# A change to a kernel

A Trainium2 kernel in raw Bass for eight cores. Each change is traced through the code before it is run; then its result is given, and at the end why.

## The inputs

From the reference program:

~~~python
D_MODEL = 1024
BATCH = 8
SEQ = 4096
DEPTH = 1
HEAD_DIM = 64
MIX_WIDTH = D_MODEL
ATTN_WIDTH = MIX_WIDTH // 2
SGU_WIDTH = MIX_WIDTH - ATTN_WIDTH
N_Q_HEADS = ATTN_WIDTH // HEAD_DIM
N_KV_HEADS = 2
Q_PER_KV = N_Q_HEADS // N_KV_HEADS
KV_WIDTH = N_KV_HEADS * HEAD_DIM
N_SGU_HEADS = 8
SGU_HEAD_DIM = SGU_WIDTH // N_SGU_HEADS
WINDOW = 128
BLOCK = 128
CHUNK = 128
NORM_EPS = 1e-5
NEG_INF = -1e30
SPLIT_SIZES = (ATTN_WIDTH, KV_WIDTH, KV_WIDTH, ATTN_WIDTH, SGU_WIDTH, SGU_WIDTH, SGU_WIDTH)
IN_WIDTH = sum(SPLIT_SIZES)
kernel_name = "hybrid_swa_sink_gmlp_parallel_heads"
def setup_inputs(seed: int = 0) -> dict:
    key = jax.random.key(seed)
    ks = jax.random.split(key, 12)
    f32 = jnp.float32
    x = jax.random.normal(ks[0], (BATCH, SEQ, D_MODEL), f32)
    norm_g = 1.0 + 0.02 * jax.random.normal(ks[1], (DEPTH, D_MODEL), f32)
    w_in = jax.random.normal(ks[2], (DEPTH, D_MODEL, IN_WIDTH), f32) * D_MODEL ** -0.5
    b_in = 0.02 * jax.random.normal(ks[3], (DEPTH, IN_WIDTH), f32)
    attn_sinks = 0.5 * jax.random.normal(ks[4], (DEPTH, N_Q_HEADS), f32)
    sgu_ln_g = 1.0 + 0.02 * jax.random.normal(ks[5], (DEPTH, SGU_WIDTH), f32)
    sgu_ln_b = 0.02 * jax.random.normal(ks[6], (DEPTH, SGU_WIDTH), f32)
    sgu_w = jax.random.normal(ks[7], (DEPTH, N_SGU_HEADS, CHUNK, CHUNK), f32) * CHUNK ** -0.5
    sgu_b = 1.0 + 0.02 * jax.random.normal(ks[8], (DEPTH, N_SGU_HEADS, CHUNK), f32)
    w_out = jax.random.normal(ks[9], (DEPTH, MIX_WIDTH, D_MODEL), f32) * MIX_WIDTH ** -0.5
    b_out = 0.02 * jax.random.normal(ks[10], (DEPTH, D_MODEL), f32)
    final_norm_g = 1.0 + 0.02 * jax.random.normal(ks[11], (D_MODEL,), f32)
    return {"x": x, "norm_g": norm_g, "w_in": w_in, "b_in": b_in,
            "attn_sinks": attn_sinks, "sgu_ln_g": sgu_ln_g, "sgu_ln_b": sgu_ln_b,
            "sgu_w": sgu_w, "sgu_b": sgu_b, "w_out": w_out, "b_out": b_out,
            "final_norm_g": final_norm_g}
~~~

## The kernel

This version passes the check below. Parts that the changes do not touch are left out, as marked.

~~~python
from contextlib import ExitStack
import numpy as np
import ml_dtypes
import concourse.bass as bass
import concourse.mybir as mybir
from concourse.bass_utils import run_bass_kernel_spmd
F32 = mybir.dt.float32
BF16 = mybir.dt.bfloat16
AF = mybir.ActivationFunctionType
ALU = mybir.AluOpType
D = 1024
T = 4096
NCORES = 8
NT = T // 128
NS = T // 512
INW = 2816
EPS = 1e-5
NCB = 22
CB_Q, CB_K, CB_V, CB_U, CB_VS, CB_ZS, CB_ZA = 0, 4, 5, 6, 10, 14, 18
FM = [0, 1, 2, 3, 4, 6, 7, 8, 9, 14, 15, 16, 17, 18, 19, 20, 21]
PA_G, PA_BIAS, PA_ID, PA_W = 0, 8, 25, 89
PB_SINK, PB_LNB, PB_LNG, PB_BV, PB_MZ, PB_MT, PB_MC, PB_W = 0, 4, 8, 12, 140, 204, 236, 300
PH_GELU, PH_SILU, PH_EXP = 0, 1, 2
PH_FUNC = (AF.Gelu, AF.Silu, AF.Exp)
LAT = 0.10
LAT_PE = 0.18
LAT_DMA = 1.6
DMA_US_PER_KB = 1.024 / 310.0
TABLE_US = 1.5
MODE_US = 0.10
class Bank:
    def __init__(self, cls, size=1):
        self.cls, self.size = cls, size
        self.at = None
        self.users = []
        self.left = 0
class Op:
    __slots__ = ("alts", "deps", "alloc", "uses", "prio", "phase", "gate", "mode", "dsem", "kb", "n", "left", "outs",
                 "eng", "fn", "fin", "index", "dval", "nready", "final", "after", "port")
    def __init__(self):
        self.outs = []
        self.fin = None
        self.final = False
class Graph:
    def __init__(self):
        self.ops = []
        self.lw = {}
        self.rd = {}
    def op(self, eng, fn, reads=(), writes=(), cost=0.1, prio=0.0, alloc=(), uses=(), phase=None, gate=None, mode=None,
           dsem=None, kb=0, final=False, after=(), port=False):
        o = Op()
        o.port = port
        o.alts = eng if isinstance(eng, dict) else {eng: (cost, fn)}
        deps = {}
        for k in reads:
            if k in self.lw:
                deps[id(self.lw[k])] = self.lw[k]
        for k in writes:
            if k in self.lw:
                deps[id(self.lw[k])] = self.lw[k]
            for r in self.rd.get(k, ()):
                deps[id(r)] = r
        for b in uses:
            w = b.users[0]
            deps[id(w)] = w
        o.deps = list(deps.values())
        o.after = tuple(after)
        o.alloc, o.uses = tuple(alloc), tuple(uses)
        for b in o.alloc:
            b.users.append(o)
        for b in o.uses:
            b.users.append(o)
        o.prio, o.phase, o.gate, o.mode, o.dsem, o.kb = prio, phase, gate, mode, dsem, kb
        o.n = len(self.ops)
        o.final = final
        for k in reads:
            self.rd.setdefault(k, []).append(o)
        for k in writes:
            self.lw[k] = o
            self.rd[k] = []
        self.ops.append(o)
        return o
class Scheduler:
    ENGS = ("pe", "act", "dve", "pool", "sp")
    CAPS = {"S": 4, "V": 2, "P": 4}
    PLACES = {"S": (0,), "V": (4, 6), "P": (6, 7, 5, 4)}
    def __init__(self, graph, warm, warmed):
        self.g, self.warm, self.warmed = graph, warm, warmed
    def run(self):
# ... lines 90 to 96 left out
        free = {e: 0.0 for e in self.ENGS}
# ... lines 98 to 109 left out
        dma_free = [0.0]
        mode = [None]
        port = [0.0]
        def now_ready(o):
            t = 0.0
            for d in o.deps:
                e = d.eng
                lat = 0.0 if (e == "pe" and "pe" in o.alts) else LAT_PE if e == "pe" else LAT
                t = max(t, d.fin + lat)
            o.nready = t
            for e in o.alts:
                avail[e].append(o)
        def pick_banks(o):
            t, got, taken = 0.0, [], set()
            for b in o.alloc:
                if used[b.cls] + b.size + sum(x.size for x, _ in got if x.cls == b.cls) > self.CAPS[b.cls]:
                    return None
                best = None
                for pref, i in enumerate(self.PLACES[b.cls]):
                    cells = range(i, i + b.size)
                    if any(bank_owner[c] is not None or c in taken for c in cells):
                        continue
                    ti = max(bank_t[c] for c in cells)
                    key = (max(ti, free["pe"]), pref)
                    if best is None or key < best[0]:
                        best = (key, i, ti)
                if best is None:
                    return None
                got.append((b, best[1]))
                taken.update(range(best[1], best[1] + b.size))
                t = max(t, best[2])
            return t, got
# ... lines 142 to 145 left out
        while done < len(ops):
            best = None
            cp = phases[cur[0]] if cur[0] < len(phases) else 1 << 30
            for e in self.ENGS:
                eb = None
                for o in avail[e]:
                    if o.phase is not None and o.phase > cp:
                        continue
                    if o.gate is not None and o.gate > cp:
                        nxt = phases[cur[0] + 1] if cur[0] + 1 < len(phases) else None
                        if not (o.gate == nxt and phase_left[cp] <= 1):
                            continue
                    banks = None
                    est = max(free[e], o.nready)
                    if o.alloc:
                        r = pick_banks(o)
                        if r is None:
                            continue
                        est, banks = max(est, r[0]), r[1]
                    if e == "pool" and o.dsem is None and o.alts[e][0] > 0.3 or e == "dve" and o.port:
                        est = max(est, port[0])
                    if len(o.alts) > 1:
                        mine = est + o.alts[e][0]
                        if any(max(free[x], o.nready) + c < mine - 1e-9 for x, (c, _) in o.alts.items() if x != e):
                            continue
                    key = (est, o.prio, o.n)
                    if eb is None or key[0] < eb[0][0] - 0.02 or (key[0] < eb[0][0] + 0.02 and key[1:] < eb[0][1:]):
                        eb = (key, o, e, banks)
                if eb is not None and (best is None or eb[0][0] < best[0][0]):
                    best = eb
            if best is None:
                raise RuntimeError("scheduler stuck at %d of %d" % (done, len(ops)))
            (est, _, _), o, e, banks = best
            cost, fn = o.alts[e]
            for x in o.alts:
                avail[x].remove(o)
            if e == "pe":
                if mode[0] != o.mode:
                    cost += MODE_US
                mode[0] = o.mode
            o.eng, o.fn = e, fn
            free[e] = est + cost
            if e == "pool" and o.dsem is None and cost > 0.3 or e == "dve" and o.port:
                port[0] = est + cost
            if o.dsem is not None:
                start = max(dma_free[0], est + cost + 0.5)
                dma_free[0] = start + o.kb * DMA_US_PER_KB
                o.fin = dma_free[0] + LAT_DMA
            else:
                o.fin = est + cost
            order[e].append(o)
            if banks:
                for b, i in banks:
                    b.at = i
                    used[b.cls] += b.size
# ... lines 201 to 231 left out
def emit(nc, order, eng_sem):
# ... lines 233 to 245 left out
        items = []
# ... lines 247 to 263 left out
    for e in merged:
        for o in merged[e]:
            if o.final:
                finals[id(o.dsem)] = (o.dsem, max(o.dval, finals.get(id(o.dsem), (None, 0))[1]))
    def run(engine, items):
        for fn, waits, inc in items:
            for sem, val in waits:
                engine.wait_ge(sem, val)
            fn(engine).then_inc(inc[0], inc[1])
    def sync(e):
        run(e, progs["sp"])
        for sem, val in finals.values():
            e.wait_ge(sem, val)
# ... lines 277 to 282 left out
def build_program():
    nc = bass.Bass("TRN2", target_bir_lowering=False)
    def din(name, shape, dt=F32):
        return nc.dram_tensor(name, list(shape), dt, kind="ExternalInput").ap()
    x_d = din("x", [T, D])
# ... lines 288 to 296 left out
    out_d = nc.dram_tensor("out", [T, D], F32, kind="ExternalOutput").ap()
    with ExitStack() as es:
        def sb(name, shape, dt):
            return es.enter_context(nc.sbuf_tensor(name, list(shape), dt))
        def sem(name):
            return es.enter_context(nc.semaphore(name))
        w_fm = sb("w_fm", [128, 17, 8, 128], BF16)
        w_vs = sb("w_vs", [128, 8, 512], BF16)
        w_v = sb("w_v", [128, 8, 128], BF16)
        w_out = sb("w_out_bf", [128, 8, D], BF16)
        xa = sb("xa", [128, 4, D], F32)
        xe = sb("xe", [128, 4, D], F32)
        xn = sb("xn", [128, 4, D], BF16)
        xT = sb("xT", [128, 2, 8, 512], BF16)
        qT = sb("qT", [128, 2, 4, 512], BF16)
        kT = sb("kT", [128, 12, 128], BF16)
        v_r = sb("v_r", [128, 12, 128], BF16)
        zaT = sb("zaT", [128, 4, 512], BF16)
        uT = sb("uT", [128, 4, 512], BF16)
        zsT = sb("zsT", [128, 4, 512], BF16)
        vs_f = sb("vs_f", [128, 3, 512], F32)
        vln = sb("vln", [128, 4, 512], BF16)
        PT = sb("PT", [128, 2, 2, 768], BF16)
        msk = sb("msk", [128, 2, 768], BF16)
        LR = sb("LR", [128, 2, 512], F32)
        mixT = sb("mixT", [128, 2, 8, 512], BF16)
        sgt = sb("sgt", [128, 2, 512], F32)
        junk = sb("junk", [128, D], BF16)
        ones64 = sb("ones64", [128, 64], BF16)
        esink = sb("esink", [128, 4], F32)
        bvs = sb("bvs_sb", [128, 512], F32)
        WT = sb("WT_bf", [128, 8, 128], BF16)
        Cmat = sb("Cmat", [128, 4, 128], F32)
        pa = sb("pack_a_sb", [128, PA_W], F32)
        pb = sb("pack_b_sb", [128, PB_W], F32)
# ... lines 332 to 335 left out
        mz, mt, mc = (pb[:, a:b].bitcast(BF16) for a, b in ((PB_MZ, PB_MT), (PB_MT, PB_MC), (PB_MC, PB_W)))
        bout = sb("bout_sb", [128, D], F32)
        gf = sb("gf_sb", [128, D], F32)
        nh = sb("neghalf", [128, 4], F32)
        dmy = sb("dmy", [128, 2], F32)
        st_ss = sb("st_ss", [128, 2, 4], F32)
        st_ms = sb("st_ms", [128, 2, 4], F32)
        st_rs = sb("st_rs", [128, 2, 4], F32)
        st_bn = sb("st_bn", [128, 3, 6], F32)
        st_mv = sb("st_mv", [128, 3, 2], F32)
        st_ve = sb("st_ve", [128, 3], F32)
        st_lr = sb("st_lr", [128, 3], F32)
        st_fs = sb("st_fs", [128, 4], F32)
        st_fm = sb("st_fm", [128, 4], F32)
        st_fr = sb("st_fr", [128, 4], F32)
        pp = es.enter_context(nc.psum_tensor("pp", [128, 8, 512], F32))
        def bank(h):
            return pp[:, h.at, :]
        def banks(h):
            return pp[:, h.at:h.at + h.size, :]
        eng_sem = {e: sem("s_" + e) for e in ("pe", "act", "dve", "pool")}
        d_xa = [sem(f"d_xa{i}") for i in range(4)]
        d_xe = [sem(f"d_xe{i}") for i in range(4)]
        d_st = [sem(f"d_st{i}") for i in range(4)]
        d_wo = [sem(f"d_wo{i}") for i in range(8)]
        d_ac = [sem(f"d_ac{i}") for i in range(4)]
        d_tr = [sem(f"d_tr{i}") for i in range(4)]
        G = Graph()
        d_once = []
        def load_const(key, dst, src, eng="act", kb=64, prio=0.0, after=()):
            s = sem(f"d_c{len(d_once)}")
            d_once.append(s)
            G.op(eng, lambda e: e.dma_start(out=dst, in_=src), writes=[key] if isinstance(key, str) else key, cost=0.5,
                 dsem=s, kb=kb, prio=prio, after=after)
        def warm(func):
            return lambda e: e.activation(out=dmy[:, 1:2], in_=dmy[:, 0:1], func=func)
        def load_xa(st, tt):
            after = [w_op[13 + 2 * tt]] if st == 1 else ()
            G.op("sp", lambda e: e.dma_start(out=xa[:, tt, :], in_=x_d[(4 * st + tt) * 128:(4 * st + tt + 1) * 128, :]),
                 writes=[("xa", tt)], cost=0.5, dsem=d_xa[tt], kb=512, prio=st - 1.5 + 0.01 * tt, after=after)
        for tt in range(4):
# ... lines 377 to 390 left out
            o = G.op("sp", lambda e: e.dma_start(out=stage, in_=win_d[cb]), writes=key, cost=0.5, dsem=s, kb=512,
                     prio=-1.4 + 0.01 * cb, after=[w_op[cb - 1]] if cb else ())
# ... lines 393 to 403 left out
        def square_x(st, tt):
            par = st % 2
            G.op("act", lambda e: e.activation(out=junk[:], in_=xa[:, tt, :], func=AF.Square, accum_out=st_ss[:, par, tt:tt + 1]),
                 reads=[("xa", tt)], writes=["junk", ("ss", par, tt)], cost=1.25, prio=(st - 1.0 if st > 1 else -2.0) + 0.01 * tt + 0.05)
        def rstd_x(st, tts):
            par = st % 2
            a, b = tts[0], tts[-1] + 1
            G.op("pool", lambda e: e.tensor_scalar(out=st_ms[:, par, a:b], in0=st_ss[:, par, a:b], scalar1=1.0 / D, scalar2=EPS,
                                                   op0=ALU.mult, op1=ALU.add),
                 reads=[("ss", par, t) for t in tts], writes=[("ms", par, t) for t in tts], cost=0.19, prio=st - 1.0 if st > 1 else -2.0)
            G.op("pool", lambda e: e.tensor_tensor(out=st_rs[:, par, a:b], in0=st_ms[:, par, a:b], in1=nh[:, 0:b - a], op=ALU.pow),
                 reads=[("ms", par, t) for t in tts] + ["nh"], writes=[("rs", par, t) for t in tts], cost=0.57, prio=st - 1.0 if st > 1 else -2.0)
        def scale_x(st, tt):
            par = st % 2
            fa = lambda e: e.activation(out=xn[:, tt % 4, :], in_=xa[:, tt, :], func=AF.Copy, scale=st_rs[:, par, tt:tt + 1])
            fd = lambda e: e.tensor_scalar(out=xn[:, tt % 4, :], in0=xa[:, tt, :], scalar1=st_rs[:, par, tt:tt + 1], scalar2=None,
                                           op0=ALU.mult)
            G.op({"act": (1.16, fa), "dve": (0.75, fd)}, None, reads=[("xa", tt), ("rs", par, tt)], writes=[("xn", tt % 4)],
                 prio=(st - 0.9 if st > 1 else -2.0) + 0.01 * tt, port=True)
            if st + 1 < NS:
                load_xa(st + 1, tt)
        def transpose_x(st, tt):
            xb = st % 2
            if st > 1:
                G.op("sp", lambda e: e.dma_start_transpose(out=xT[:, xb, :, tt * 128:(tt + 1) * 128], in_=xn[:, tt % 4, :]),
                     reads=[("xn", tt % 4)], writes=[("xT", xb, tt)], cost=0.5, dsem=d_tr[tt], kb=400, prio=st - 0.8 + 0.04 * tt)
                return
            h = Bank("P")
            def tr(e):
                pt = bank(h).bitcast(BF16).rearrange("p (c t) -> p c t", c=8)
                for c in range(8):
                    ins = e.transpose(pt[:, c, :], xn[:, tt % 4, c * 128:(c + 1) * 128], ident)
                return ins
            G.op("pe", tr, reads=[("xn", tt % 4), "c_ident"], cost=0.47, alloc=[h], prio=st - 0.8 + 0.04 * tt, mode="full")
            out = xT[:, xb, :, tt * 128:(tt + 1) * 128]
            def ps(h=h):
                return bank(h).bitcast(BF16).rearrange("p (c t) -> p c t", c=8)
            G.op({"dve": (0.68, lambda e: e.tensor_copy(out=out, in_=ps())), "act": (1.06, lambda e: e.activation(out=out, in_=ps(), func=AF.Copy))},
                 None, uses=[h], writes=[("xT", xb, tt)], prio=st - 0.79 + 0.04 * tt)
        def fm_group(st, cb, dst, key, func, prio):
            h = Bank("P")
            xb = st % 2
            def mm(e):
                for k in range(8):
                    ins = e.matmul(bank(h), lhsT=w_fm[:, FM.index(cb), k, :], rhs=xT[:, xb, k, :], start=(k == 0), stop=(k == 7))
                return ins
# ... lines 450 to 467 left out
            def mmv(e):
                for tt in range(4):
                    for k in range(8):
                        ins = e.matmul(bank(h)[:, tt * 128:(tt + 1) * 128], lhsT=xT[:, xb, k, tt * 128:(tt + 1) * 128],
                                       rhs=w_v[:, k, :], start=(k == 0), stop=(k == 7))
                return ins
            G.op("pe", mmv, reads=[("xT", xb, t) for t in range(4)] + [("w", CB_V)], cost=1.79, alloc=[h], prio=v0 + 0.3, mode="full")
            def vsrc(lo, a, b):
                return bank(h).rearrange("p (a c) -> p a c", a=4)[lo:lo + 64, a:b, :]
            def vop(lo, a, b, slot):
                G.op("dve", lambda e: e.tensor_tensor(out=v_r[lo:lo + 64, slot:slot + b - a, :], in0=vsrc(lo, a, b),
                                                      in1=bv_bc[lo:lo + 64].unsqueeze(1).to_broadcast([64, b - a, 128]), op=ALU.add),
                     uses=[h], reads=["c_bv"], writes=[("v", lo, slot + i) for i in range(b - a)], cost=0.15 + 0.134 * (b - a), prio=v0 + 0.3)
# ... lines 481 to 486 left out
        def vs_first(hs):
            for c in range(4):
                def mmvs(e, c=c):
                    for tt in range(4):
                        for k in range(8):
                            ins = e.matmul(bank(hs[tt])[:, c * 128:(c + 1) * 128], lhsT=xT[:, 0, k, tt * 128:(tt + 1) * 128],
                                           rhs=w_vs[:, k, c * 128:(c + 1) * 128], start=(k == 0), stop=(k == 7))
                    return ins
                G.op("pe", mmvs, reads=[("xT", 0, t) for t in range(4)] + [("w", CB_VS + c)],
                     writes=[("vs0", t) for t in range(4)], cost=1.8, alloc=hs if c == 0 else (),
                     uses=() if c == 0 else hs, prio=-0.38 + 0.02 * c, mode="full")
        def vs_tile(st, tt, h=None):
            xb, vb = st % 2, (4 * st + tt) % 3
            v0 = st - 0.38 + 0.02 * tt
            if h is None:
                h = Bank("P")
                def mmvs(e):
                    for k in range(8):
                        ins = e.matmul(bank(h), lhsT=xT[:, xb, k, tt * 128:(tt + 1) * 128], rhs=w_vs[:, k, :], start=(k == 0),
                                       stop=(k == 7))
                    return ins
                G.op("pe", mmvs, reads=[("xT", xb, tt)] + [("w", CB_VS + c) for c in range(4)], cost=1.73,
                     alloc=[h], prio=v0, mode="full")
            G.op("dve", lambda e: e.tensor_tensor(out=vs_f[:, vb, :], in0=bank(h), in1=bvs[:], op=ALU.add), uses=[h],
                 reads=([("vs0", tt)] if st == 0 else []) + ["c_bvs"], writes=[("vs_f", vb)], cost=0.68, prio=v0 - 0.3)
            G.op("act", lambda e: e.activation(out=vs_f[:, vb, :], in_=vs_f[:, vb, :], func=AF.Gelu), writes=[("vs_f", vb)],
                 cost=0.6, prio=v0 - 0.3, phase=3 * st + PH_GELU)
            G.op("dve", lambda e: e.bn_stats(out=st_bn[:, vb, :], in_=vs_f[:, vb, :]), reads=[("vs_f", vb)], writes=[("bn", vb)],
                 cost=0.69, prio=v0)
            G.op("dve", lambda e: e.bn_aggr(out=st_mv[:, vb, :], in_=st_bn[:, vb, :]), reads=[("bn", vb)], writes=[("mv", vb)],
                 cost=0.18, prio=v0)
            G.op("pool", lambda e: e.tensor_scalar(out=st_ve[:, vb:vb + 1], in0=st_mv[:, vb, 1:2], scalar1=1.0, scalar2=EPS,
                                                   op0=ALU.mult, op1=ALU.add),
                 reads=[("mv", vb)], writes=[("ve", vb)], cost=0.19, prio=v0)
            G.op("pool", lambda e: e.tensor_tensor(out=st_lr[:, vb:vb + 1], in0=st_ve[:, vb:vb + 1], in1=nh[:, 0:1], op=ALU.pow),
                 reads=[("ve", vb), "nh"], writes=[("lr", vb)], cost=0.57, prio=v0)
            G.op("dve", lambda e: e.tensor_scalar(out=vln[:, tt, :], in0=vs_f[:, vb, :], scalar1=st_mv[:, vb, 0:1],
                                                  scalar2=st_lr[:, vb:vb + 1], op0=ALU.subtract, op1=ALU.mult),
                 reads=[("vs_f", vb), ("mv", vb), ("lr", vb)], writes=[("vln", tt)], cost=0.55, prio=v0 + 0.1, port=True)
        def gelu_part(st):
            for c in range(4):
                fm_group(st, CB_U + c, uT[:, c, :], ("uT", c), AF.Gelu, st - 0.46 + 0.02 * c)
            hs = [Bank("P") if st == 0 else None for _ in range(4)]
            if st == 0:
                vs_first(hs)
            for tt in range(4):
                vs_tile(st, tt, hs[tt])
        def silu_part(st):
            for c in range(4):
                fm_group(st, CB_ZS + c, zsT[:, c, :], ("zsT", c), AF.Silu, st - 0.22 + 0.02 * c)
            for c in range(4):
                fm_group(st, CB_ZA + c, zaT[:, c, :], ("zaT", c), AF.Silu, st - 0.14 + 0.02 * c)
        def mix_part(st):
            mb = st % 2
            for jj in range(4):
                h = Bank("P")
                def mmg(e, jj=jj, h=h):
                    for pc in range(4):
                        for hh in range(2):
                            hd = 2 * jj + hh
                            ins = e.matmul(bank(h)[hh * 64:(hh + 1) * 64, pc * 128:(pc + 1) * 128],
                                           lhsT=vln[:, pc, hd * 64:(hd + 1) * 64], rhs=WT[:, hd, :], start=True, stop=True)
                    return ins
                v0 = st - 0.12 + 0.01 * jj
                G.op("pe", mmg, reads=[("vln", pc) for pc in range(4)] + ["WT"], cost=0.45, alloc=[h], prio=v0 - 5, mode="col")
                sb_ = jj % 2
                G.op("pool", lambda e, jj=jj: e.tensor_tensor(out=uT[:, jj, :], in0=uT[:, jj, :], in1=zsT[:, jj, :], op=ALU.mult),
                     reads=[("uT", jj), ("zsT", jj)], writes=[("uT", jj)], cost=1.27, prio=v0)
                G.op("dve", lambda e, jj=jj, h=h, sb_=sb_: e.scalar_tensor_tensor(
                    out=sgt[:, sb_, :].rearrange("p (c t) -> p c t", c=4), in0=bank(h).rearrange("p (c t) -> p c t", c=4),
                    scalar=lng[:, jj:jj + 1], in1=Cmat[:, jj, :].unsqueeze(1).to_broadcast([128, 4, 128]), op0=ALU.mult, op1=ALU.add),
                    uses=[h], reads=["c_lng", ("Cmat", jj)], writes=[("sgt", sb_)], cost=0.745, prio=v0 - 0.5)
                fn = lambda e, jj=jj, sb_=sb_: e.tensor_tensor(out=mixT[:, mb, 4 + jj, :], in0=sgt[:, sb_, :], in1=uT[:, jj, :], op=ALU.mult)
                G.op({"dve": (0.70, fn), "pool": (1.16, fn)}, None, reads=[("sgt", sb_), ("uT", jj)],
                     writes=[("mixS", mb, jj), ("mst", 2 * mb), ("mst", 2 * mb + 1)], prio=v0, port=True)
        def attention(st, j):
            n = 4 * st + j
            qb, mb = st % 2, st % 2
            ph = 3 * st + PH_EXP
            v0 = st + 0.1 * j
            p2 = n % 2
            first = n == 0
            s0, s1, s2 = ((n - 1) % 12, n % 12, (n + 1) % 12)
            S = Bank("S", 4)
            def mms(e):
                sv = banks(S)
                for q0, cs in ((0, (0, 3)), (1, (3, 4))):
                    for g in range(2):
                        gs = slice(g * 64, (g + 1) * 64)
                        for r, slot in ((0, s1), (1, s0)):
                            if first and r == 1:
                                continue
                            ins = e.matmul(sv[r * 64:(r + 1) * 64, 2 * g + q0, 0:128 * (cs[1] - cs[0])], lhsT=kT[gs, slot, r * 64:(r + 1) * 64],
# ... lines 580 to 593 left out
                def ex(e):
                    e.activation(out=PT[0:64, p2, :, 0:384], in_=banks(S)[0:64, 0::2, 0:384], func=AF.Exp, scale=0.125)
                    e.activation(out=PT[0:64, p2, :, 384:512], in_=banks(S)[0:64, 1::2, 0:128], func=AF.Exp, scale=0.125)
                    return e.activation(out=PT[64:128, p2, :, 512:768], in_=banks(S)[64:128, 1::2, 128:384], func=AF.Exp, scale=0.125)
                def mk(e):
                    e.tensor_tensor(out=PT[0:64, p2, :, 0:512], in0=PT[0:64, p2, :, 0:512], in1=msk[0:64, :, 0:512], op=ALU.mult)
                    return e.tensor_tensor(out=PT[64:128, p2, :, 512:768], in0=PT[64:128, p2, :, 512:768], in1=msk[64:128, :, 512:768], op=ALU.mult)
            else:
                def ex(e):
                    return e.activation(out=PT[:, p2, :, :].rearrange("p g (b c) -> p (g b) c", b=2), in_=banks(S)[:, :, 0:384], func=AF.Exp, scale=0.125)
                def mk(e):
                    return e.tensor_tensor(out=PT[:, p2, :, :], in0=PT[:, p2, :, :], in1=msk[:], op=ALU.mult)
            G.op("act", ex, uses=[S], writes=[("PT", p2)], cost=2.0 if first else 1.47, prio=v0 - 0.5, phase=ph)
            G.op("dve", mk, reads=["msk"], writes=[("PT", p2)], cost=0.96, prio=v0 - 0.5, port=True)
            V = Bank("V", 2)
            def mmpv(e):
# ... lines 610 to 627 left out
                return ins
            vkeys = [("v", 0, s1), ("v", 64, s2), ("v", 64, s1)] + ([] if first else [("v", 0, s0)])
            G.op("pe", mmpv, reads=[("PT", p2)] + vkeys + ["ones64"],
                 cost=0.80, alloc=[V], prio=v0 - 11, mode="col")
            lb = n % 2
            def lnop(e):
                for c in range(4):
                    ins = e.activation(out=LR[:, lb, c * 128:(c + 1) * 128].rearrange("p (h q) -> p h q", h=2),
                                       in_=banks(V)[:, :, 256 + c * 64:320 + c * 64], func=AF.Ln, bias=esink[:, c:c + 1])
                return ins
            G.op("act", lnop, uses=[V], reads=["esink"], writes=[("LR", lb)], cost=1.25, prio=v0 - 0.6, phase=ph)
            G.op("act", lambda e: e.activation(out=LR[:, lb, :], in_=LR[:, lb, :], func=AF.Exp, scale=-1.0), reads=[("LR", lb)],
                 writes=[("LR", lb)], cost=0.63, prio=v0 - 0.6, phase=ph)
            G.op("pool", lambda e: e.tensor_tensor(out=LR[:, lb, :].rearrange("p (c q) -> p c q", c=4),
                                                   in0=LR[:, lb, :].rearrange("p (c q) -> p c q", c=4),
                                                   in1=zaT[:, :, j * 128:(j + 1) * 128], op=ALU.mult),
                 reads=[("LR", lb)] + [("zaT", c) for c in range(4)], writes=[("LR", lb)], cost=1.15, prio=v0 - 0.5)
            G.op("dve", lambda e: e.tensor_tensor(out=mixT[:, mb, 0:4, j * 128:(j + 1) * 128].rearrange("p c (h q) -> p c h q", h=2),
                                                  in0=banks(V)[:, :, 0:256].rearrange("p h (c q) -> p c h q", c=4),
                                                  in1=LR[:, lb, :].rearrange("p (c h q) -> p c h q", c=4, h=2), op=ALU.mult),
                 uses=[V], reads=[("LR", lb)], writes=[("mixA", mb, j), ("mst", 2 * mb), ("mst", 2 * mb + 1)], cost=0.69, prio=v0 - 0.6)
        def load_xe(n):
            s = n % 4
            st = n // 4
            G.op("sp", lambda e: e.dma_start(out=xe[:, s, :], in_=x_d[n * 128:(n + 1) * 128, :]), writes=[("xe", s, 0), ("xe", s, 1)],
                 cost=0.5, dsem=d_xe[s], kb=512, prio=st + 0.2 + 0.1 * s)
            G.op("pool", lambda e: e.dma_start(out=xe[:, s, :], in_=bout[:], accum_op=ALU.add), reads=["c_bout"],
                 writes=[("xe", s, 0), ("xe", s, 1)], cost=0.8, dsem=d_ac[s], kb=700, prio=st + 0.4 + 0.1 * s)
        def out_tile(n):
            st, tt, s = n // 4, n % 4, n % 4
            mb = st % 2
            v0 = st + 1.0 + 0.12 * tt
            if st == NS - 1:
                v0 = st + 0.3 + 0.1 * tt
            for hf in range(2):
                h = Bank("P")
                def mmo(e, hf=hf, h=h):
                    for ec in range(8):
                        ins = e.matmul(bank(h), lhsT=mixT[:, mb, ec, tt * 128:(tt + 1) * 128], rhs=w_out[:, ec, hf * 512:(hf + 1) * 512],
                                       start=(ec == 0), stop=(ec == 7))
                    return ins
                G.op("pe", mmo, reads=[("mixA", mb, tt)] + [("mixS", mb, jj) for jj in range(4)] + [("w_out", k) for k in range(8)],
                     cost=1.73, alloc=[h], prio=v0 + 0.05 * hf, mode="full")
                G.op("dve", lambda e, hf=hf, h=h: e.tensor_tensor(out=xe[:, s, hf * 512:(hf + 1) * 512], in0=bank(h),
                                                                  in1=xe[:, s, hf * 512:(hf + 1) * 512], op=ALU.add),
                     uses=[h], writes=[("xe", s, hf)], cost=0.68, prio=v0 - 0.5)
            G.op("act", lambda e: e.activation(out=junk[:], in_=xe[:, s, :], func=AF.Square, accum_out=st_fs[:, s:s + 1]),
                 reads=[("xe", s, 0), ("xe", s, 1)], writes=["junk", ("fs", s)], cost=1.25, prio=v0)
            G.op("pool", lambda e: e.tensor_scalar(out=st_fm[:, s:s + 1], in0=st_fs[:, s:s + 1], scalar1=1.0 / D, scalar2=EPS,
                                                   op0=ALU.mult, op1=ALU.add), reads=[("fs", s)], writes=[("fm", s)], cost=0.19, prio=v0)
            G.op("pool", lambda e: e.tensor_tensor(out=st_fr[:, s:s + 1], in0=st_fm[:, s:s + 1], in1=nh[:, 0:1], op=ALU.pow),
                 reads=[("fm", s), "nh"], writes=[("fr", s)], cost=0.57, prio=v0)
            G.op("dve", lambda e: e.scalar_tensor_tensor(out=xe[:, s, :], in0=xe[:, s, :], scalar=st_fr[:, s:s + 1], in1=gf[:],
                                                         op0=ALU.mult, op1=ALU.mult),
                 reads=[("fr", s), "c_gf"], writes=[("xe", s, 0), ("xe", s, 1)], cost=1.29, prio=v0, port=True)
            G.op("sp", lambda e: e.dma_start(out=out_d[n * 128:(n + 1) * 128, :], in_=xe[:, s, :]),
                 reads=[("xe", s, 0), ("xe", s, 1)], cost=0.5, dsem=d_xe[s], kb=512, prio=v0, final=True)
        def setup_late():
            stage_w = LR[:].rearrange("p a (h t) -> p (a h) t", t=128)
            load_const([("LR", 0), ("LR", 1)], stage_w, wT_d, eng="sp", kb=512, prio=-0.95, after=[w_op[21]])
            load_const(["c_sink", "c_lnb", "c_lng", "c_bv", "c_mask"], pb[:], pb_d, eng="sp", kb=134, prio=-1.4 + 0.055)
            load_const("c_bvs", bvs[:], bvs_d, eng="sp", kb=256, prio=-1.4 + 0.125)
            load_const("c_bsB", Cmat[:], bsB_d, eng="sp", kb=256, prio=-0.94, after=[w_op[21]])
            G.op("dve", lambda e: e.tensor_tensor(out=WT[:], in0=stage_w, in1=mc.unsqueeze(1).to_broadcast([128, 8, 128]), op=ALU.mult),
                 reads=[("LR", 0), ("LR", 1), "c_mask"], writes=["WT"], cost=1.2, prio=-0.3)
            G.op("act", lambda e: e.activation(out=esink[:], in_=pb[:, PB_SINK:PB_SINK + 4], func=AF.Exp), reads=["c_sink"], writes=["esink"], cost=0.25,
                 prio=0, phase=PH_EXP)
            for g in range(2):
                G.op("dve", lambda e, g=g: e.tensor_copy(out=msk[:, g, 0:512].rearrange("p (c q) -> p c q", c=4),
                                                         in_=mz.unsqueeze(1).to_broadcast([128, 4, 128])),
                     reads=["c_mask"], writes=["msk"], cost=0.4, prio=-0.3, port=True)
                G.op("dve", lambda e, g=g: e.tensor_copy(out=msk[:, g, 512:768].rearrange("p (c q) -> p c q", c=4),
                                                         in_=mt.unsqueeze(1).to_broadcast([128, 4, 64])),
                     reads=["c_mask"], writes=["msk"], cost=0.3, prio=-0.3, port=True)
            h = Bank("P")
            def cmat_mm(e):
                for jj in range(4):
                    for hh in range(2):
                        ins = e.matmul(bank(h)[hh * 64:(hh + 1) * 64, jj * 128:(jj + 1) * 128], lhsT=ones64[:, :], rhs=WT[:, 2 * jj + hh, :],
                                       start=True, stop=True)
                return ins
            G.op("pe", cmat_mm, reads=["ones64", "WT"], alloc=[h], cost=0.6, prio=-0.3, mode="col")
            def cm(e):
                for jj in range(4):
                    ins = e.scalar_tensor_tensor(out=Cmat[:, jj, :], in0=bank(h)[:, jj * 128:(jj + 1) * 128], scalar=lnb[:, jj:jj + 1],
                                                 in1=Cmat[:, jj, :], op0=ALU.mult, op1=ALU.add)
                return ins
            G.op("dve", cm, uses=[h], reads=["c_lnb"], writes=["c_bsB"] + [("Cmat", jj) for jj in range(4)], cost=1.3, prio=-0.3)
            load_const("c_bout", bout[:], bout_d, eng="sp", kb=512, prio=-0.3, after=[w_op[21]])
            load_const("c_gf", gf[:], gf_d, eng="sp", kb=512, prio=-0.3, after=[w_op[21]])
        def load_w_out():
            wout_v = wout_d.rearrange("(k p) c -> k p c", p=128)
            for k in range(8):
                G.op("pool", lambda e, k=k: e.dma_start(out=w_out[:, k, :], in_=wout_v[k]), reads=[("w", 21)], writes=[("w_out", k)],
                     dsem=d_wo[k], kb=512, cost=0.6, prio=-0.1)
        for cb in range(NCB):
            load_w(cb)
        for tt in range(4):
# ... lines 726 to 735 left out
        for st in range(NS):
# ... lines 737 to 747 left out
            if st > 0:
                for tt in range(4):
                    load_xe(4 * (st - 1) + tt)
                    out_tile(4 * (st - 1) + tt)
            for j in range(4):
                attention(st, j)
            if st + 1 < NS:
                gelu_part(st + 1)
                silu_part(st + 1)
                mix_part(st + 1)
        for tt in range(4):
            load_xe(4 * (NS - 1) + tt)
            out_tile(4 * (NS - 1) + tt)
        sched = Scheduler(G, warm, warmed)
        order = sched.run()
        global _MAKESPAN, _ORDER
        _MAKESPAN, _ORDER = sched.makespan, order
# ... lines 765 to 769 left out
    w_out = np.asarray(inp["w_out"])[0]
# ... lines 771 to 785 left out
    def words(m):
        return np.ascontiguousarray(m.astype(ml_dtypes.bfloat16)).view(f32)
# ... lines 788 to 797 left out
_NC_CACHE = {}
# ... lines 799 to 813 left out
~~~

## The check

Each version is built for the chip and then run in the instruction-level simulator with its race detector on. The run must end, and the outputs must be finite and agree with the reference within bounds. A version can fail by a data race, a semaphore race, a deadlock, NaN or inf, wrong values, a read of memory that it has not written, or a refusal by the build. The simulator fills memory that was never written with NaN and refuses most reads of bytes that still belong to an earlier tile. The race detector takes semaphore waits and drains, with what follows from them, as order. Queue order serves between TensorE's matmuls and transposes, except in the row-tile case below; on another engine it does not order a compute instruction's write after an earlier compute instruction's read, whatever the distance. It also counts as data races, when nothing orders them, two engines on one PSUM bank and 32-partition quadrant, reads included; two matmuls from different row tiles of one tiling mode into one bank and quadrant; and two Pool instructions in which different Q7 cores both read or both write the same 16 partitions, the cores being counted from each operand's start partition. A wait on an engine's compute instruction covers its earlier compute instructions. Most reads of SBUF or PSUM bytes last written under another tensor's name are refused, padding included.

## Change 1, to the kernel above

~~~diff
--- before.py
+++ after.py
@@ -36,7 +36,7 @@
         self.left = 0
 class Op:
     __slots__ = ("alts", "deps", "alloc", "uses", "prio", "phase", "gate", "mode", "dsem", "kb", "n", "left", "outs",
-                 "eng", "fn", "fin", "index", "dval", "nready", "final", "after", "port")
+                 "eng", "fn", "fin", "index", "dval", "nready", "final", "after", "port", "lat")
     def __init__(self):
         self.outs = []
         self.fin = None
@@ -47,9 +47,9 @@
         self.lw = {}
         self.rd = {}
     def op(self, eng, fn, reads=(), writes=(), cost=0.1, prio=0.0, alloc=(), uses=(), phase=None, gate=None, mode=None,
-           dsem=None, kb=0, final=False, after=(), port=False):
+           dsem=None, kb=0, final=False, after=(), port=False, lat=LAT_DMA):
         o = Op()
-        o.port = port
+        o.port, o.lat = port, lat
         o.alts = eng if isinstance(eng, dict) else {eng: (cost, fn)}
         deps = {}
         for k in reads:
@@ -119,6 +119,8 @@
             o.nready = t
             for e in o.alts:
                 avail[e].append(o)
+        def shares(o, e):
+            return e == "pool" and o.dsem is None and o.alts[e][0] > 0.3 or e == "dve" and o.port
         def pick_banks(o):
             t, got, taken = 0.0, [], set()
             for b in o.alloc:
@@ -162,11 +164,11 @@
                         if r is None:
                             continue
                         est, banks = max(est, r[0]), r[1]
-                    if e == "pool" and o.dsem is None and o.alts[e][0] > 0.3 or e == "dve" and o.port:
+                    if shares(o, e):
                         est = max(est, port[0])
                     if len(o.alts) > 1:
                         mine = est + o.alts[e][0]
-                        if any(max(free[x], o.nready) + c < mine - 1e-9 for x, (c, _) in o.alts.items() if x != e):
+                        if any(max(free[x], o.nready, port[0] if shares(o, x) else 0.0) + c < mine - 1e-9 for x, (c, _) in o.alts.items() if x != e):
                             continue
                     key = (est, o.prio, o.n)
                     if eb is None or key[0] < eb[0][0] - 0.02 or (key[0] < eb[0][0] + 0.02 and key[1:] < eb[0][1:]):
@@ -185,12 +187,12 @@
                 mode[0] = o.mode
             o.eng, o.fn = e, fn
             free[e] = est + cost
-            if e == "pool" and o.dsem is None and cost > 0.3 or e == "dve" and o.port:
+            if shares(o, e):
                 port[0] = est + cost
             if o.dsem is not None:
                 start = max(dma_free[0], est + cost + 0.5)
                 dma_free[0] = start + o.kb * DMA_US_PER_KB
-                o.fin = dma_free[0] + LAT_DMA
+                o.fin = dma_free[0] + o.lat
             else:
                 o.fin = est + cost
             order[e].append(o)
@@ -314,13 +316,14 @@
         zaT = sb("zaT", [128, 4, 512], BF16)
         uT = sb("uT", [128, 4, 512], BF16)
         zsT = sb("zsT", [128, 4, 512], BF16)
-        vs_f = sb("vs_f", [128, 3, 512], F32)
+        vs_f = sb("vs_f", [128, 4, 512], F32)
         vln = sb("vln", [128, 4, 512], BF16)
         PT = sb("PT", [128, 2, 2, 768], BF16)
         msk = sb("msk", [128, 2, 768], BF16)
         LR = sb("LR", [128, 2, 512], F32)
         mixT = sb("mixT", [128, 2, 8, 512], BF16)
         sgt = sb("sgt", [128, 2, 512], F32)
+        raw = xn[:].rearrange("p a b -> p (a b)").bitcast(F32).rearrange("p (c t) -> p c t", c=4)
         junk = sb("junk", [128, D], BF16)
         ones64 = sb("ones64", [128, 64], BF16)
         esink = sb("esink", [128, 4], F32)
@@ -341,10 +344,10 @@
         st_ss = sb("st_ss", [128, 2, 4], F32)
         st_ms = sb("st_ms", [128, 2, 4], F32)
         st_rs = sb("st_rs", [128, 2, 4], F32)
-        st_bn = sb("st_bn", [128, 3, 6], F32)
-        st_mv = sb("st_mv", [128, 3, 2], F32)
-        st_ve = sb("st_ve", [128, 3], F32)
-        st_lr = sb("st_lr", [128, 3], F32)
+        st_bn = sb("st_bn", [128, 4, 6], F32)
+        st_mv = sb("st_mv", [128, 4, 2], F32)
+        st_ve = sb("st_ve", [128, 4], F32)
+        st_lr = sb("st_lr", [128, 4], F32)
         st_fs = sb("st_fs", [128, 4], F32)
         st_fm = sb("st_fm", [128, 4], F32)
         st_fr = sb("st_fr", [128, 4], F32)
@@ -426,7 +429,7 @@
             xb = st % 2
             if st > 1:
                 G.op("sp", lambda e: e.dma_start_transpose(out=xT[:, xb, :, tt * 128:(tt + 1) * 128], in_=xn[:, tt % 4, :]),
-                     reads=[("xn", tt % 4)], writes=[("xT", xb, tt)], cost=0.5, dsem=d_tr[tt], kb=400, prio=st - 0.8 + 0.04 * tt)
+                     reads=[("xn", tt % 4)], writes=[("xT", xb, tt)], cost=0.5, dsem=d_tr[tt], kb=400, lat=4.0, prio=st - 0.8 + 0.04 * tt)
                 return
             h = Bank("P")
             def tr(e):
@@ -496,7 +499,7 @@
                      writes=[("vs0", t) for t in range(4)], cost=1.8, alloc=hs if c == 0 else (),
                      uses=() if c == 0 else hs, prio=-0.38 + 0.02 * c, mode="full")
         def vs_tile(st, tt, h=None):
-            xb, vb = st % 2, (4 * st + tt) % 3
+            xb, vb = st % 2, (4 * st + tt) % 4
             v0 = st - 0.38 + 0.02 * tt
             if h is None:
                 h = Bank("P")
@@ -506,7 +509,7 @@
                                        stop=(k == 7))
                     return ins
                 G.op("pe", mmvs, reads=[("xT", xb, tt)] + [("w", CB_VS + c) for c in range(4)], cost=1.73,
-                     alloc=[h], prio=v0, mode="full")
+                     alloc=[h], prio=v0, mode="full", gate=3 * st - 1)
             G.op("dve", lambda e: e.tensor_tensor(out=vs_f[:, vb, :], in0=bank(h), in1=bvs[:], op=ALU.add), uses=[h],
                  reads=([("vs0", tt)] if st == 0 else []) + ["c_bvs"], writes=[("vs_f", vb)], cost=0.68, prio=v0 - 0.3)
             G.op("act", lambda e: e.activation(out=vs_f[:, vb, :], in_=vs_f[:, vb, :], func=AF.Gelu), writes=[("vs_f", vb)],
@@ -548,7 +551,7 @@
                                            lhsT=vln[:, pc, hd * 64:(hd + 1) * 64], rhs=WT[:, hd, :], start=True, stop=True)
                     return ins
                 v0 = st - 0.12 + 0.01 * jj
-                G.op("pe", mmg, reads=[("vln", pc) for pc in range(4)] + ["WT"], cost=0.45, alloc=[h], prio=v0 - 5, mode="col")
+                G.op("pe", mmg, reads=[("vln", pc) for pc in range(4)] + ["WT", ("Cmat", jj)], cost=0.45, alloc=[h], prio=v0 - 5, mode="col")
                 sb_ = jj % 2
                 G.op("pool", lambda e, jj=jj: e.tensor_tensor(out=uT[:, jj, :], in0=uT[:, jj, :], in1=zsT[:, jj, :], op=ALU.mult),
                      reads=[("uT", jj), ("zsT", jj)], writes=[("uT", jj)], cost=1.27, prio=v0)
@@ -562,8 +565,9 @@
         def attention(st, j):
             n = 4 * st + j
             qb, mb = st % 2, st % 2
-            ph = 3 * st + PH_EXP
-            v0 = st + 0.1 * j
+            last = st == NS - 1
+            ph = 3 * (st - 1 if last else st) + PH_EXP
+            v0 = st - 1 + 0.5 + 0.1 * j if last else st + 0.1 * j
             p2 = n % 2
             first = n == 0
             s0, s1, s2 = ((n - 1) % 12, n % 12, (n + 1) % 12)
@@ -638,6 +642,12 @@
             G.op("act", lnop, uses=[V], reads=["esink"], writes=[("LR", lb)], cost=1.25, prio=v0 - 0.6, phase=ph)
             G.op("act", lambda e: e.activation(out=LR[:, lb, :], in_=LR[:, lb, :], func=AF.Exp, scale=-1.0), reads=[("LR", lb)],
                  writes=[("LR", lb)], cost=0.63, prio=v0 - 0.6, phase=ph)
+            if last:
+                G.op("dve", lambda e: e.tensor_tensor(out=raw[:, :, j * 128:(j + 1) * 128].rearrange("p c (h q) -> p c h q", h=2),
+                                                      in0=banks(V)[:, :, 0:256].rearrange("p h (c q) -> p c h q", c=4),
+                                                      in1=LR[:, lb, :].rearrange("p (c h q) -> p c h q", c=4, h=2), op=ALU.mult),
+                     uses=[V], reads=[("LR", lb)], writes=[("raw", j)] + [("xn", i) for i in range(4)], cost=0.69, prio=v0 - 0.6)
+                return
             G.op("pool", lambda e: e.tensor_tensor(out=LR[:, lb, :].rearrange("p (c q) -> p c q", c=4),
                                                    in0=LR[:, lb, :].rearrange("p (c q) -> p c q", c=4),
                                                    in1=zaT[:, :, j * 128:(j + 1) * 128], op=ALU.mult),
@@ -646,16 +656,28 @@
                                                   in0=banks(V)[:, :, 0:256].rearrange("p h (c q) -> p c h q", c=4),
                                                   in1=LR[:, lb, :].rearrange("p (c h q) -> p c h q", c=4, h=2), op=ALU.mult),
                  uses=[V], reads=[("LR", lb)], writes=[("mixA", mb, j), ("mst", 2 * mb), ("mst", 2 * mb + 1)], cost=0.69, prio=v0 - 0.6)
+        def gate_last():
+            mb = (NS - 1) % 2
+            for c in range(4):
+                fn = lambda e, c=c: e.tensor_tensor(out=mixT[:, mb, c, :], in0=raw[:, c, :], in1=zaT[:, c, :], op=ALU.mult)
+                G.op({"dve": (0.70, fn), "pool": (1.16, fn)}, None, reads=[("raw", j) for j in range(4)] + [("zaT", c)],
+                     writes=[("mixA", mb, j) for j in range(4)] if c == 0 else [("mixC", c)], prio=NS - 1.6 + 0.01 * c, port=True)
         def load_xe(n):
             s = n % 4
             st = n // 4
-            G.op("sp", lambda e: e.dma_start(out=xe[:, s, :], in_=x_d[n * 128:(n + 1) * 128, :]), writes=[("xe", s, 0), ("xe", s, 1)],
-                 cost=0.5, dsem=d_xe[s], kb=512, prio=st + 0.2 + 0.1 * s)
-            G.op("pool", lambda e: e.dma_start(out=xe[:, s, :], in_=bout[:], accum_op=ALU.add), reads=["c_bout"],
-                 writes=[("xe", s, 0), ("xe", s, 1)], cost=0.8, dsem=d_ac[s], kb=700, prio=st + 0.4 + 0.1 * s)
+            if st == NS - 1:
+                r, sems, keys = xa, d_wo, [("xa", s)]
+            else:
+                r, sems, keys = xe, d_ac, [("xe", s, 0), ("xe", s, 1)]
+                G.op("sp", lambda e: e.dma_start(out=xe[:, s, :], in_=x_d[n * 128:(n + 1) * 128, :]), writes=keys,
+                     cost=0.5, dsem=d_xe[s], kb=512, prio=st + 0.2 + 0.1 * s)
+            G.op("pool", lambda e: e.dma_start(out=r[:, s, :], in_=bout[:], accum_op=ALU.add), reads=["c_bout"],
+                 writes=keys, cost=0.95, dsem=sems[s], kb=700, lat=2.5, prio=st + 0.4 + 0.1 * s)
         def out_tile(n):
             st, tt, s = n // 4, n % 4, n % 4
             mb = st % 2
+            r, rk, dst_ = (xa, "xh", d_st) if st == NS - 1 else (xe, "xe", d_xe)
+            rin = [("xa", s)] if st == NS - 1 else []
             v0 = st + 1.0 + 0.12 * tt
             if st == NS - 1:
                 v0 = st + 0.3 + 0.1 * tt
@@ -666,22 +688,22 @@
                         ins = e.matmul(bank(h), lhsT=mixT[:, mb, ec, tt * 128:(tt + 1) * 128], rhs=w_out[:, ec, hf * 512:(hf + 1) * 512],
                                        start=(ec == 0), stop=(ec == 7))
                     return ins
-                G.op("pe", mmo, reads=[("mixA", mb, tt)] + [("mixS", mb, jj) for jj in range(4)] + [("w_out", k) for k in range(8)],
+                G.op("pe", mmo, reads=[("mixA", mb, tt)] + ([("mixC", c) for c in (1, 2, 3)] if st == NS - 1 else []) + [("mixS", mb, jj) for jj in range(4)] + [("w_out", k) for k in range(8)],
                      cost=1.73, alloc=[h], prio=v0 + 0.05 * hf, mode="full")
-                G.op("dve", lambda e, hf=hf, h=h: e.tensor_tensor(out=xe[:, s, hf * 512:(hf + 1) * 512], in0=bank(h),
-                                                                  in1=xe[:, s, hf * 512:(hf + 1) * 512], op=ALU.add),
-                     uses=[h], writes=[("xe", s, hf)], cost=0.68, prio=v0 - 0.5)
-            G.op("act", lambda e: e.activation(out=junk[:], in_=xe[:, s, :], func=AF.Square, accum_out=st_fs[:, s:s + 1]),
-                 reads=[("xe", s, 0), ("xe", s, 1)], writes=["junk", ("fs", s)], cost=1.25, prio=v0)
+                G.op("dve", lambda e, hf=hf, h=h: e.tensor_tensor(out=r[:, s, hf * 512:(hf + 1) * 512], in0=bank(h),
+                                                                  in1=r[:, s, hf * 512:(hf + 1) * 512], op=ALU.add),
+                     uses=[h], reads=rin, writes=[(rk, s, hf)], cost=0.68, prio=v0 - 0.5)
+            G.op("act", lambda e: e.activation(out=junk[:], in_=r[:, s, :], func=AF.Square, accum_out=st_fs[:, s:s + 1]),
+                 reads=[(rk, s, 0), (rk, s, 1)], writes=["junk", ("fs", s)], cost=1.25, prio=v0)
             G.op("pool", lambda e: e.tensor_scalar(out=st_fm[:, s:s + 1], in0=st_fs[:, s:s + 1], scalar1=1.0 / D, scalar2=EPS,
                                                    op0=ALU.mult, op1=ALU.add), reads=[("fs", s)], writes=[("fm", s)], cost=0.19, prio=v0)
             G.op("pool", lambda e: e.tensor_tensor(out=st_fr[:, s:s + 1], in0=st_fm[:, s:s + 1], in1=nh[:, 0:1], op=ALU.pow),
                  reads=[("fm", s), "nh"], writes=[("fr", s)], cost=0.57, prio=v0)
-            G.op("dve", lambda e: e.scalar_tensor_tensor(out=xe[:, s, :], in0=xe[:, s, :], scalar=st_fr[:, s:s + 1], in1=gf[:],
+            G.op("dve", lambda e: e.scalar_tensor_tensor(out=r[:, s, :], in0=r[:, s, :], scalar=st_fr[:, s:s + 1], in1=gf[:],
                                                          op0=ALU.mult, op1=ALU.mult),
-                 reads=[("fr", s), "c_gf"], writes=[("xe", s, 0), ("xe", s, 1)], cost=1.29, prio=v0, port=True)
-            G.op("sp", lambda e: e.dma_start(out=out_d[n * 128:(n + 1) * 128, :], in_=xe[:, s, :]),
-                 reads=[("xe", s, 0), ("xe", s, 1)], cost=0.5, dsem=d_xe[s], kb=512, prio=v0, final=True)
+                 reads=[("fr", s), "c_gf"], writes=[(rk, s, 0), (rk, s, 1)], cost=1.29, prio=v0, port=True)
+            G.op("sp", lambda e: e.dma_start(out=out_d[n * 128:(n + 1) * 128, :], in_=r[:, s, :]),
+                 reads=[(rk, s, 0), (rk, s, 1)], cost=0.5, dsem=dst_[s], kb=512, prio=v0, final=True)
         def setup_late():
             stage_w = LR[:].rearrange("p a (h t) -> p (a h) t", t=128)
             load_const([("LR", 0), ("LR", 1)], stage_w, wT_d, eng="sp", kb=512, prio=-0.95, after=[w_op[21]])
@@ -706,7 +728,7 @@
                         ins = e.matmul(bank(h)[hh * 64:(hh + 1) * 64, jj * 128:(jj + 1) * 128], lhsT=ones64[:, :], rhs=WT[:, 2 * jj + hh, :],
                                        start=True, stop=True)
                 return ins
-            G.op("pe", cmat_mm, reads=["ones64", "WT"], alloc=[h], cost=0.6, prio=-0.3, mode="col")
+            G.op("pe", cmat_mm, reads=["ones64", "WT"], alloc=[h], cost=0.6, prio=-9, mode="col")
             def cm(e):
                 for jj in range(4):
                     ins = e.scalar_tensor_tensor(out=Cmat[:, jj, :], in0=bank(h)[:, jj * 128:(jj + 1) * 128], scalar=lnb[:, jj:jj + 1],
@@ -751,6 +773,8 @@
                     out_tile(4 * (st - 1) + tt)
             for j in range(4):
                 attention(st, j)
+            if st == NS - 1:
+                gate_last()
             if st + 1 < NS:
                 gelu_part(st + 1)
                 silu_part(st + 1)
~~~

### Trace

1. Hunks in order.
- `Op`/`Graph.op`: a `lat` field, default `LAT_DMA`.
- `shares`: names the port test, and the alternative-engine comparison now includes `port[0]`.
- `o.fin` uses `o.lat`.
- `vs_f`, `st_bn`, `st_mv`, `st_ve`, `st_lr`: 3 to 4 slots, `vb` is now modulo 4.
- `raw`: an fp32 view of `xn`, [128,4,512].
- Transposing DMA: `lat=4.0`.
- `mmvs`: `gate=3*st-1`.
- `mmg` also reads `("Cmat", jj)`.
- `attention`: the last stripe (st=7) moves to phase 20, writes `raw`, and skips the `zaT` multiply and the `mixT` write.
- `gate_last`: four multiplies `raw*zaT` into `mixT[:,1,c,:]`.
- `load_xe`/`out_tile`: stripe 7 uses `xa`, `d_wo`, `d_st` and key `xh`.
- `cmat_mm`: priority -9.
- Main loop: calls `gate_last()`.

2. Space, per partition. Weights 34816+8192+2048+16384 = 61440. `xa`, `xe`, `xn`, `xT` add 57344: 118784. `qT`, `kT`, `v_r` add 14336: 133120. `zaT`, `uT`, `zsT` add 12288: 145408. `vs_f` 8192, `vln` 4096, `PT` 6144, `msk` 3072, `LR` 4096: 171008. `mixT` 16384, `sgt` 4096, `junk` 2048, `ones64` 128, `esink` 16: 193680. `bvs`, `WT`, `Cmat` 6144: 199824. `pa` 356, `pb` 1200, `bout` and `gf` 8192, `nh` and `dmy` 24: 209596. Statistics now 304: 209900. The Trainium skill gives about 208 KiB usable, 212992 bytes. About 3 KiB remain, more than padding of the small tensors needs. Lines 332 to 335 are left out; the added growth is only about 2.1 KB.

3. Scheduler. Can the new comparison leave an alternative op with no engine? For `e`, `mine` is max(free, nready, port if shared)+cost; the rival uses the same expression. Ops with alternatives have no `alloc`, so the cheapest engine is never skipped.

4. `gate=3*st-1`. For st=1 it is 2, for st=7 it is 20: both are EXP phases that exist (attention(0), attention(6)). `mmvs` may run once that phase is current, or next with one op left. Its bank is drained by an unphased DVE add into `vs_f[vb]`. With four slots, slot `tt` of stripe st was last used by stripe st-1, whose GELU phase 3(st-1) precedes the EXP phase. So no bank waits for a later phase. At st=0 `vs_first` holds four P banks; four slots drain all of them without waiting for a slot to be recycled.

5. Phases. Phase 23 had only the attention of stripe 7; it vanishes. Does anything in phase 20 depend on phase 21 or 22? attention(7) needs q, k, v of stripe 7, `PT`, `LR`, `esink` and the `xn` keys. It no longer reads `zaT(7)`, which is written in phase 22. `gate_last` reads `zaT` but has no phase. `qkv` and part of the loop are left out; the q/k/v eviction code visible (`vop`) has no phase. Could P banks held for a later phase block V? The early gate opens with `phase_left[cp] <= 1`; the chain exp, ln, exp means that the last remaining ACT op already has its V. That closes it on the printed lines.

6. `mmg` reading `Cmat`. It reads after `cm`, which already had to precede the DVE op. `cm` depends on `cmat_mm`, `WT` and the constants, nothing from `mmg`: no cycle. `cmat_mm` at -9 only moves up in choice.

7. `raw` on `xn`. 4×1024×2 = 8192 bytes = 4×512×4. Each attention(7,j) writes `("raw",j)` and all four `("xn",i)` keys, so it depends on the readers of `xn`, the transposing DMAs of stripe 7, through their semaphore. attention(7) needs q from `xT(7)`, so those transposes are earlier in the graph. No later `scale_x` exists: st stops at 7. Same tensor name, every byte written by j=0..3 before `gate_last`. The multiply has one PSUM input and one SBUF input, as VectorE permits.

8. Values. Before: `LR*zaT`, then times PV. Now `raw = PV*LR`, then `raw*zaT`. `raw[:, c, j*128+...]` and `zaT[:, c, :]` use the same (c, t) layout. The intermediate is fp32. On GpSimd `fn` touches SBUF only, from partition 0 on each operand, so core shares match.

9. `gate_last` write keys. c=0 writes `("mixA",1,0..3)`; c=1..3 write only `("mixC",c)`. Do these overwrite `mixT[:,1,c,:]` that out_tile(20..23), stripe 5, still reads? Only c=0 has a direct dependency on those PE readers. For c=1..3 the path is `zaT[c]` (ACT SILU, phase 22), which waits on the ZA matmul group of stripe 7 on PE. A wait on that group covers all earlier PE instructions. So order holds if the stripe 5 `mmo` groups precede that group in PE order. They become ready once stripe 5's `mixA` is written, after phase 17, with priority 6.0 to 6.41; ZA(7) has priority 6.86 and its SILU is in phase 22. Between lie phases 18 to 21, and their DVE drains normally run far earlier too. It is not declared by key, but the schedule would have to hold a ready group for about a whole stripe. The `stage` keys `mst` concern startup loads, long past. This remains a small risk, not a failure shown.

10. Readers in out_tile(7): `mixA`, `mixC` 1..3 and `mixS`. All eight `ec` slices are covered.

11. Residual in `xa`. `load_xa(7,tt)` is issued from `scale_x(6,tt)`. The accumulate writes `("xa",s)`, so it follows the load, `square_x(7)` and `scale_x(7)`; x is raw there because `scale_x` writes `xn`. The DVE adds read `("xa",s)` and write `("xh",s,hf)` on disjoint halves. The Square reads both halves, the final multiply waits for it, and the store reads both. Nobody reuses `xa` later. The accumulate is a GpSimd DMA, the path the skill's DMA page requires for accumulation.

12. `d_wo` reuse. `w_out` load k gives 16; accumulate s gives 32 on `d_wo[s]`. Can the PE wait for 16 be met by the second DMA? The accumulate waits on `scale_x(7)`, whose `xn` slot waits on the transpose DMA of stripe 6, which waits on PE readers of `xT` of stripe 4. On PE these follow the first `mmo` of stripe 0 that waited for `w_out`, given the stripe priorities. So the first 16 is consumed long before. The DVE wait of 32 needs both. `emit` is partly left out.

13. `d_st` reuse. It was declared before and its printed use is none; left-out `load_w` may use it for staging on `sp`. The stores are the end of a chain behind all weights. `finals` keeps the largest value per semaphore, so both `d_xe` (stripe 6) and `d_st` (stripe 7) stores are awaited.

14. Weighing. The riskiest new accesses are the c=1..3 writes to `mixT` without `mixA`; PE order behind the `zaT` wait closes them on any plausible schedule. Next is `d_wo` counting, closed by the transpose chain. No certain fault stands; a pass is forecast, with a data race as the leading alternative.

Verdict before the run: it passes the check (chance of passing: 80 in 100).

### Result

The version passed the check. It also gave the right result on a Trainium2 chip.

## Why change 1 passed

A near version failed with a semaphore race:

~~~text
SemaphoreRace: Pool (I-6159) increments semaphore 124:d_ac0 from 96 to 112 and is not ordered after DVE (I-5493)'s wait for it >= 96, which can be met by Pool (I-6124) (incremented it to 96) and also by this update: on hardware the wait may pass after either.
~~~

From that version to this one:

~~~diff
--- before.py
+++ after.py
@@ -667,5 +667,5 @@
             st = n // 4
             if st == NS - 1:
-                r, sems, keys = xa, d_ac, [("xa", s)]
+                r, sems, keys = xa, d_wo, [("xa", s)]
             else:
                 r, sems, keys = xe, d_ac, [("xe", s, 0), ("xe", s, 1)]
~~~

The easiest place to break is the counting of the `bout` accumulate DMAs. For `xe`, the key `("xe", s, hf)` makes each accumulate on `d_ac[s]` follow the reload, the earlier store and so the DVE add that waited for the previous count. Stripe 7 accumulates into `xa` under `[("xa", s)]`, and that chain does not reach it.

In the near version it still incremented `d_ac`. The message shows this: Pool I-6159 raises `d_ac0` from 96 to 112 without being ordered after DVE I-5493's wait for 96, which I-6124 also meets. Two `xe` accumulates would be ordered by the chain above, so one of the two is the `xa` accumulate; the message does not say which. The rule, a wait that two increments can meet, comes from the message.

`r, sems, keys = xa, d_wo, [("xa", s)]` moves it to a semaphore with one earlier increment, the `w_out` load to 16. The first `mmo` waits for all eight loads. The accumulate follows `scale_x(7)`, whose `xn` slot waits on stripe 6's transposing DMA, which waits on PE readers of stripe 4's `xT`. Those include `mmvs`, gated at 11. By then attention of stripe 2 has rewritten parts of `mixT[:,0]`, after stripe 0's `mmo`.

The trace in hindsight. Step 12 decided it: it named the reuse of `d_wo` and the transpose chain, though it left stripe 0's `mmo` coming first to "given the stripe priorities"; the phase gate and the `mixA` rewrites give firmer order. It never considered why `d_ac` would fail.

For the gate `3*st-1` step 5's "the last remaining ACT op already has its V" does not apply: the early opening comes when the gate is the next phase, so the current one is 3*st-2, a SILU phase (19 before gate 20), which needs no V.

The result settles the doubt of step 9 about the `mixC` writes for the schedule built. Steps 2, 5, 12 and 13 touched left-out lines.

To carry over. When a DMA moves to another buffer but keeps its semaphore, check that the new dependency chain still orders each increment after every wait that it could also meet, or after the increments which that wait counts; otherwise use a semaphore for which one of the two provably holds.
